# Reordering of the dilated-branch merge between VectorE and ScalarE: exponents computed in their own pair's trip

A Trainium2 kernel in raw Bass, reviewed for correctness before it was run.

## The reference

~~~python
import jax, jax.numpy as jnp
from jax import lax
import numpy as np
D_MODEL = 1024
BATCH = 1
SEQ = 2048
DEPTH = 1
HEAD_DIM = 64
ROPE_THETA = 10000.0
RMS_EPS = 1e-6
NEG_INF = -1e30
DIL_PAIRS = ((128, 1), (512, 4), (2048, 16))
DIL_HEADS = 4
DIL_TOTAL_HEADS = len(DIL_PAIRS) * DIL_HEADS
DIL_W = DIL_TOTAL_HEADS * HEAD_DIM
DIL_BLOCK = 64
SWA_Q_HEADS = 8
SWA_KV_HEADS = 2
SWA_WINDOW = 128
SWA_BLOCK = 128
SWA_QW = SWA_Q_HEADS * HEAD_DIM
SWA_KVW = SWA_KV_HEADS * HEAD_DIM
N_BRANCHES = 2
IN_SPLITS = tuple(int(v) for v in np.cumsum([DIL_W, DIL_W, DIL_W, SWA_QW, SWA_KVW, SWA_KVW, D_MODEL]))
IN_WIDTH = 3 * DIL_W + SWA_QW + 2 * SWA_KVW + N_BRANCHES * D_MODEL
MOE_GROUPS = 4
EXPERTS_PER_GROUP = 8
N_EXPERTS = MOE_GROUPS * EXPERTS_PER_GROUP
TOP_K = 2
D_EXPERT = 512
MOE_BLOCK = 128
N_MOD = 6
kernel_name = 'hybrid_dilated_swa_hmoe_adaln_encoder'
def rms_norm(x, g):
    x32 = x.astype(jnp.float32)
    y = x32 * lax.rsqrt(jnp.mean(x32 * x32, axis=-1, keepdims=True) + RMS_EPS)
    return y.astype(x.dtype) * g
def rope(t, positions):
    half = HEAD_DIM // 2
    inv_freq = ROPE_THETA ** (-jnp.arange(half, dtype=jnp.float32) * (2.0 / HEAD_DIM))
    ang = positions.astype(jnp.float32)[..., None] * inv_freq
    cos = jnp.cos(ang)[:, :, None, :]
    sin = jnp.sin(ang)[:, :, None, :]
    t32 = t.astype(jnp.float32)
    t1, t2 = t32[..., :half], t32[..., half:]
    return jnp.concatenate([t1 * cos - t2 * sin, t2 * cos + t1 * sin], axis=-1).astype(t.dtype)
def band_attention(q, k, v, window, block, sink=None):
    bt, length, hq, dh = q.shape
    hkv = k.shape[2]
    grp = hq // hkv
    nb = -(-length // block)
    lp = nb * block
    ks = block + 2 * window
    q = jnp.pad(q, ((0, 0), (0, lp - length), (0, 0), (0, 0)))
    kv_pad = ((0, 0), (window, lp - length + window), (0, 0), (0, 0))
    k = jnp.pad(k, kv_pad)
    v = jnp.pad(v, kv_pad)
    slab = jnp.arange(nb)[:, None] * block + jnp.arange(ks)[None, :]
    kb = k[:, slab]
    vb = v[:, slab]
    qb = q.reshape(bt, nb, block, hkv, grp, dh)
    s = jnp.einsum('bnqhgd,bnkhd->bnhgqk', qb, kb, preferred_element_type=jnp.float32) * (dh ** -0.5)
    rel = jnp.arange(ks)[None, :] - window - jnp.arange(block)[:, None]
    kpos = slab - window
    mask = (jnp.abs(rel) <= window)[None] & ((kpos >= 0) & (kpos < length))[:, None, :]
    s = jnp.where(mask[None, :, None, None], s, NEG_INF)
    m = jnp.max(s, axis=-1)
    if sink is not None:
        sk = sink.astype(jnp.float32).reshape(hkv, grp)[None, None, :, :, None]
        m = jnp.maximum(m, sk)
    e = jnp.exp(s - m[..., None])
    denom = jnp.sum(e, axis=-1)
    if sink is not None:
        denom = denom + jnp.exp(sk - m)
    o = jnp.einsum('bnhgqk,bnkhd->bnqhgd', e, vb.astype(jnp.float32))
    o = o / jnp.moveaxis(denom, -1, 2)[..., None]
    o = o.reshape(bt, lp, hq, dh)[:, :length]
    lse = jnp.moveaxis(m + jnp.log(denom), -1, 2).reshape(bt, lp, hq)[:, :length]
    return o.astype(q.dtype), lse
def to_strided(t, d):
    b, s = t.shape[0], t.shape[1]
    t = t.reshape((b, s // d, d) + t.shape[2:])
    t = jnp.swapaxes(t, 1, 2)
    return t.reshape((b * d, s // d) + t.shape[3:])
def from_strided(t, d, batch):
    length = t.shape[1]
    t = t.reshape((batch, d) + t.shape[1:])
    t = jnp.swapaxes(t, 1, 2)
    return t.reshape((batch, length * d) + t.shape[3:])
def dilated_attention(q, k, v):
    batch = q.shape[0]
    outs, lses = [], []
    for g, (w, d) in enumerate(DIL_PAIRS):
        sl = slice(g * DIL_HEADS, (g + 1) * DIL_HEADS)
        o, l = band_attention(to_strided(q[:, :, sl], d), to_strided(k[:, :, sl], d),
                              to_strided(v[:, :, sl], d), w // (2 * d), DIL_BLOCK)
        outs.append(from_strided(o, d, batch))
        lses.append(from_strided(l, d, batch))
    alpha = jax.nn.softmax(jnp.stack(lses), axis=0)
    o = jnp.stack(outs).astype(jnp.float32)
    return jnp.einsum('gbsh,gbshd->bshd', alpha, o).astype(q.dtype)
def token_mixer(h, positions, w_in, sink_logits, w_branch_a, w_branch_b, w_out):
    b, s, _ = h.shape
    p = h @ w_in
    qa, ka, va, qb, kb, vb, ga, gb = jnp.split(p, IN_SPLITS, axis=-1)
    heads = lambda t, n: t.reshape(b, s, n, HEAD_DIM)
    o_a = dilated_attention(rope(heads(qa, DIL_TOTAL_HEADS), positions),
                            rope(heads(ka, DIL_TOTAL_HEADS), positions),
                            heads(va, DIL_TOTAL_HEADS))
    o_b, _ = band_attention(rope(heads(qb, SWA_Q_HEADS), positions),
                            rope(heads(kb, SWA_KV_HEADS), positions),
                            heads(vb, SWA_KV_HEADS), SWA_WINDOW, SWA_BLOCK, sink_logits)
    y_a = o_a.reshape(b, s, -1) @ w_branch_a
    y_b = o_b.reshape(b, s, -1) @ w_branch_b
    merged = jax.nn.sigmoid(ga) * y_a + jax.nn.sigmoid(gb) * y_b
    return merged @ w_out
def hier_moe(h, w_group, b_group, w_route, b_route, w_gate, w_up, w_down):
    b, s, d = h.shape
    n = b * s
    t = h.reshape(n, d)
    glog = (t @ w_group).astype(jnp.float32) + b_group
    gprob = jax.nn.softmax(glog, axis=-1)
    gsel = jnp.argmax(glog, axis=-1)
    gw = jnp.take_along_axis(gprob, gsel[:, None], axis=1)[:, 0]
    elog = ((t @ w_route).astype(jnp.float32) + b_route).reshape(n, MOE_GROUPS, EXPERTS_PER_GROUP)
    elog = jnp.take_along_axis(elog, gsel[:, None, None], axis=1)[:, 0]
    topw, topi = lax.top_k(jax.nn.softmax(elog, axis=-1), TOP_K)
    topw = topw / jnp.sum(topw, axis=-1, keepdims=True) * gw[:, None]
    expert = gsel[:, None] * EXPERTS_PER_GROUP + topi
    a = n * TOP_K
    flat_e = expert.reshape(a).astype(jnp.int32)
    flat_tok = jnp.repeat(jnp.arange(n, dtype=jnp.int32), TOP_K)
    order = jnp.argsort(flat_e, stable=True)
    se = flat_e[order]
    counts = jnp.zeros((N_EXPERTS,), jnp.int32).at[flat_e].add(1)
    starts = jnp.cumsum(counts) - counts
    padded = (counts + MOE_BLOCK - 1) // MOE_BLOCK * MOE_BLOCK
    pend = jnp.cumsum(padded)
    pstarts = pend - padded
    dest_sorted = pstarts[se] + (jnp.arange(a, dtype=jnp.int32) - starts[se])
    dest = jnp.zeros((a,), jnp.int32).at[order].set(dest_sorted)
    rows = (-(-a // MOE_BLOCK) + N_EXPERTS) * MOE_BLOCK
    nblk = rows // MOE_BLOCK
    row_tok = jnp.full((rows,), n, jnp.int32).at[dest].set(flat_tok)
    t_pad = jnp.concatenate([t, jnp.zeros((1, d), t.dtype)], axis=0)
    x_rows = t_pad[row_tok].reshape(nblk, MOE_BLOCK, d)
    blk_e = jnp.clip(jnp.searchsorted(pend, jnp.arange(nblk) * MOE_BLOCK, side='right'), 0, N_EXPERTS - 1)
    def expert_block(args):
        xb, e = args
        return (jax.nn.silu(xb @ w_gate[e]) * (xb @ w_up[e])) @ w_down[e]
    y_rows = lax.map(expert_block, (x_rows, blk_e)).reshape(rows, d)
    picked = y_rows[dest].reshape(n, TOP_K, d)
    out = jnp.einsum('nk,nkd->nd', topw.astype(h.dtype), picked)
    return out.reshape(b, s, d)
def setup_inputs(seed: int = 0) -> dict:
    key = jax.random.key(seed)
    ks = jax.random.split(key, 20)
    f32 = jnp.float32
    nrm = lambda k, shape, fan: jax.random.normal(k, shape, f32) * (fan ** -0.5)
    L, D = DEPTH, D_MODEL
    return {
        'x': jax.random.normal(ks[0], (BATCH, SEQ, D), f32),
        'c': jax.random.normal(ks[1], (BATCH, D), f32),
        'positions': jnp.broadcast_to(jnp.arange(SEQ, dtype=jnp.int32), (BATCH, SEQ)),
        'w_ada': nrm(ks[2], (L, D, N_MOD * D), D),
        'b_ada': 0.02 * jax.random.normal(ks[3], (L, N_MOD * D), f32),
        'g_mix': 1.0 + 0.05 * jax.random.normal(ks[4], (L, D), f32),
        'w_in': nrm(ks[5], (L, D, IN_WIDTH), D),
        'sink_logits': jax.random.normal(ks[6], (L, SWA_Q_HEADS), f32),
        'w_branch_a': nrm(ks[7], (L, DIL_HEADS * HEAD_DIM, D), DIL_HEADS * HEAD_DIM),
        'w_branch_b': nrm(ks[8], (L, SWA_QW, D), SWA_QW),
        'w_out': nrm(ks[9], (L, D, D), D),
        'g_ffn': 1.0 + 0.05 * jax.random.normal(ks[10], (L, D), f32),
        'w_group': nrm(ks[11], (L, D, MOE_GROUPS), D),
        'b_group': 0.01 * jax.random.normal(ks[12], (L, MOE_GROUPS), f32),
        'w_route': nrm(ks[13], (L, D, N_EXPERTS), D),
        'b_route': 0.01 * jax.random.normal(ks[14], (L, N_EXPERTS), f32),
        'w_expert_gate': nrm(ks[15], (L, N_EXPERTS, D, D_EXPERT), D),
        'w_expert_up': nrm(ks[16], (L, N_EXPERTS, D, D_EXPERT), D),
        'w_expert_down': nrm(ks[17], (L, N_EXPERTS, D_EXPERT, D), D_EXPERT),
        'g_final': 1.0 + 0.05 * jax.random.normal(ks[18], (D,), f32),
    }
def reference(x, c, positions, w_ada, b_ada, g_mix, w_in, sink_logits, w_branch_a, w_branch_b,
              w_out, g_ffn, w_group, b_group, w_route, b_route, w_expert_gate, w_expert_up,
              w_expert_down, g_final):
    cs = jax.nn.silu(c)
    for l in range(DEPTH):
        mod = cs @ w_ada[l] + b_ada[l]
        sh1, sc1, gt1, sh2, sc2, gt2 = jnp.split(mod, N_MOD, axis=-1)
        h = rms_norm(x, g_mix[l]) * (1.0 + sc1[:, None]) + sh1[:, None]
        x = x + gt1[:, None] * token_mixer(h, positions, w_in[l], sink_logits[l],
                                           w_branch_a[l], w_branch_b[l], w_out[l])
        h = rms_norm(x, g_ffn[l]) * (1.0 + sc2[:, None]) + sh2[:, None]
        x = x + gt2[:, None] * hier_moe(h, w_group[l], b_group[l], w_route[l], b_route[l],
                                        w_expert_gate[l], w_expert_up[l], w_expert_down[l])
    return rms_norm(x, g_final)
_drawn_inputs = setup_inputs
def setup_inputs(seed=0):
    import zlib
    import numpy as np
    out = dict(_drawn_inputs(seed))
    spreads = {}
    factors = {'sink_logits': 8.0, 'b_group': 3.189, 'b_route': 3.824}
    for name, (base, spread) in spreads.items():
        noise = np.random.default_rng([zlib.crc32(name.encode()), seed]).standard_normal(out[name].shape)
        drawn = base * np.exp(spread * noise) if base else spread * noise
        out[name] = __import__('jax').numpy.asarray(drawn.astype(out[name].dtype))
    for name, factor in factors.items():
        out[name] = (out[name] * factor).astype(out[name].dtype)
    return out
~~~

## The kernel before

This version passed the check below.

Parts that the change does not touch are left out, as marked.

~~~python
import numpy as np
import concourse.bass as bass
from concourse import mybir
from contextlib import ExitStack
F32 = mybir.dt.float32
F32R = mybir.dt.float32r
BF16 = mybir.dt.bfloat16
F16 = mybir.dt.float16
I32 = mybir.dt.int32
ALU = mybir.AluOpType
ACT = mybir.ActivationFunctionType
AX = mybir.AxisListType
ds = bass.ds
P = 128
SEQ = 2048
D = 1024
KD = D // P
TT = SEQ // P
HD = 64
HALF = HD // 2
DILATIONS = (1, 4, 16)
DIL_HEADS = 4
SWA_HEADS = 8
SCALE = HD ** -0.5
EPS = 1e-6
NEG = -1e30
THETA = 10000.0
N_MOD = 6
E = 32
GROUPS = 4
PER_GROUP = E // GROUPS
DE = 512
KE = DE // P
BLK = 128
MAX_BLOCKS = SEQ * 2 // BLK + E
CHUNK = 512
PAD_ROWS = P
ROUND = 4
ROUNDS = SEQ // P // ROUND
NORM_FROM = 4
assert 2 * (N_MOD * D // CHUNK - NORM_FROM) == TT
LAG = ROUND + 1
RING = 6
PIECES = KD + KE
assert PIECES == 2 * RING
MOD_CHUNKS = N_MOD * D // CHUNK
MOD_HALVES = 2 * MOD_CHUNKS
MOD_LOADS = MOD_HALVES // 4
OUT_LOADS = KD // 4
PASSES = 8
PASS_COLS = 384
TILES_PER_GROUP = 2 * TT
PIECE = PASS_COLS // 2
SWA_T0 = 3 * TILES_PER_GROUP
STEPS = 4 * TILES_PER_GROUP
STAT = HD + 2
OUT_K = 6
GATE_COLS = KD * 2 * P + OUT_K * P
CHUNKS = SEQ // CHUNK
# ... lines 60 to 82 left out
def body(nc, A, out, ctx, debug):
    kind = "ExternalOutput" if debug else "Internal"
    def dram(name, shape, dt=F32):
        return nc.dram_tensor(name, shape, dt, kind=kind).ap()
# ... lines 87 to 286 left out
    bank = [ctx.enter_context(nc.psum_tensor(f"bank{i}", [P, 512], F32)) for i in range(3)]
    S_ps = ctx.enter_context(nc.psum_tensor("S_ps", [P, 2, 512], F32))
    E_ps = ctx.enter_context(nc.psum_tensor("E_ps", [P, 2, 512], F32))
    O_ps = ctx.enter_context(nc.psum_tensor("O_ps", [P, 512], F32))
    PS = [bank[0], bank[1], bank[2], S_ps[:, 0, :], S_ps[:, 1, :], E_ps[:, 0, :], E_ps[:, 1, :], O_ps]
    sems = {}
    def sem(name):
        if name not in sems:
            sems[name] = ctx.enter_context(nc.semaphore(name))
# ... lines 296 to 298 left out
    MAGIC = 1.5 * 2.0 ** 23
# ... lines 300 to 351 left out
    def acc_row(t):
        return acc[:, ds(t % (2 * ROUND), 1), :].rearrange("p a n -> p (a n)")
    def pair_loop(eng, pair):
        with eng.Fori(0, TT // 4 - 1) as i:
            for c in range(2):
                pair(i, c, True)
        for c in range(2):
            pair(TT // 4 - 1, c, c == 0)
    def chunk_loops(eng, chunk):
        with eng.Fori(0, CHUNKS // 2 - 1) as i:
# ... lines 362 to 366 left out
    def _(sp):
# ... lines 368 to 411 left out
        def step(T, c, gs, loads):
            g = gs[4]
            if g is not None:
                S = T - 3
# ... lines 416 to 455 left out
        with sp.Fori(0, TT // 4 - 1) as i:
            for c in range(2):
                pair = 2 * i + c
                sp.wait_ge(sem("oa_ready"), pair + 1)
                dilated_in(pair + 2, c)
                sp.wait_ge(sem("oT_done"), 2 * pair + 3)
                windowed_in(pair + 2, c)
                merge_out(pair, c)
        for c in range(2):
            merge_out(TT // 2 - 2 + c, c)
        for c in range(2):
            sp.wait_ge(sem(f"oT_out{c}"), 16 * (TT // 4 + 1))
        def branch_inputs(q, cc):
            sp.dma_start(o_in[cc][:], oT_d[:, :, ds(q * CHUNK, CHUNK)]).then_inc(sem("o_in"), 16)
        def chunk(q, cc, more):
            with sp.Fori(0, KD // 2) as i:
                for c in range(2):
                    for j in range(2):
                        gate_piece((2 * i + c + 1) % KD, j, 2 * (KD * q + 2 * i + c) + j + 1)
            if more:
                sp.wait_ge(sem("gates_done"), KD * q + 2)
                branch_inputs(q + 1, 1 - cc)
# ... lines 478 to 566 left out
        for r in range(ROUND):
            outputs_in(r, r)
        def last_round(q, more):
            for r in range(ROUND):
                t = ROUND * q + r
                if more:
                    sp.wait_ge(sem("acc_ready"), t + 1)
                    outputs_in(t + ROUND, r)
# ... lines 575 to 704 left out
    def _(act):
# ... lines 706 to 711 left out
            act.wait_ge(sem(f"w_in{c}"), 16 * (n // 2 + 1))
            k = weight_row(n)
            raw = w_raw[c][:].rearrange("p (a m) -> p a m", a=1)
            nc.scalar.activation(w_hi[:, ds(k, 1), c * PIECE:(c + 1) * PIECE], raw, ACT.Copy).then_inc(sem("w_hi_ready"), 1)
        def squares(q):
            act.wait_ge(sem(f"x_in{q % 2}"), 16 * (q // 2 + 1))
            wait(act, sem("xT_done"), ROUND * q)
            for r in range(ROUND):
                wait(act, sem("sumsq"), ROUND * q + r)
                nc.scalar.activation(xn[0][:], x_round[q % 2][:, r, :], ACT.Square, accum_out=ssq1[:, r:r + 1]).then_inc(sem("sumsq"), 1)
            act.wait_ge(sem("meansq"), q + 1)
            nc.scalar.activation(rms1[:], ms1[:], ACT.Sqrt).then_inc(sem("rms"), 1)
        def scale_row(t):
            act.wait_ge(sem("rstd"), t // ROUND + 1)
            wait(act, sem("xT_done"), t - 1)
            nc.scalar.activation(xn[t % 2][:], x_round[t // ROUND % 2][:, t % ROUND, :], ACT.Copy, scale=rstd1[:, t % ROUND:t % ROUND + 1]).then_inc(sem("xn_ready"), 1)
        squares(0)
        act.wait_ge(sem("reduced"), 2)
        nc.scalar.activation(sin_t[:], ang[:], ACT.Sin).then_inc(sem("angles_ready"), 1)
        nc.scalar.activation(cos_t[:], turn[:], ACT.Sin).then_inc(sem("angles_ready"), 1)
        for j in range(TT // 2):
            scale_row(2 * j)
            scale_row(2 * j + 1)
            for n in (2 * j, 2 * j + 1):
                raise_piece(n, n % 2)
            if j % 2 == 1 and (j + 1) // 2 < ROUNDS:
                squares((j + 1) // 2)
        act.wait_ge(sem("h_all"), TT)
        act.wait_ge(sem("rows_out"), 16 * (MOD_CHUNKS - NORM_FROM))
        raise_tile(0, 0, 0)
        act.wait_ge(sem("attn_consts"), 1)
        def take_projection(T, c, g):
            act.wait_ge(sem("proj_done"), T + 1)
            wait(act, sem("rot_done"), T)
            t = tile_of(T)
            src = bank[c]
            nq = 256 if g < 3 else 320
            nc.scalar.activation(qk_raw[:, 0:nq], src[:, 0:nq], ACT.Copy)
            if g < 3:
                nc.scalar.activation(v_dil[HD:P, ds(t, 1), :], src[0:HD, 256:384].rearrange("p (a m) -> p a m", a=1), ACT.Copy)
                last = nc.scalar.activation(v_dil[0:HD, ds(t + 1, 1), :], src[HD:P, 256:384].rearrange("p (a m) -> p a m", a=1), ACT.Copy)
            else:
                last = nc.scalar.activation(v_swa[:, ds(t + 1, 1), :], src[:, 320:384].rearrange("p (a m) -> p a m", a=1), ACT.Copy)
            last.then_inc(sem("proj_evicted"), 1)
        def step(T, c, gs, loads):
            if gs[0] is not None:
                raise_tile(T + 1, 1 - c, gs[0])
            if loads and not (isinstance(T, int) and T + TT >= PASSES * TT):
                raise_piece(T + TT, c)
            g2, g3 = gs[3], gs[4]
            def probs_T(u):
                n = unit(g3, T - 3, u)
                act.wait_ge(sem("eT_done"), n + 1)
                w = 256 if g3 < 3 else 384
                src = E_ps[:, 0, :] if g3 < 3 else E_ps[:, :, 0:384]
                if g3 < 3:
                    src = src.rearrange("p (h w) -> p h w", h=2)
                nc.scalar.activation(eT[:, :, 0:w], src, ACT.Copy).then_inc(sem("eT_ready"), 1)
            def exponentials(u):
                n = unit(g2, T - 2, u)
                act.wait_ge(sem("max_ready"), n + 1)
                w = 256 if g2 < 3 else 384
                row = o_row[c][u]
                for h in range(2):
                    last = nc.scalar.activation(e_sb[u][:, h, 0:w], e_sb[u][:, h, 0:w], ACT.Exp, bias=row[:, h, HD:HD + 1],
                                                scale=SCALE, accum_out=row[:, h, HD + 1:HD + 2])
                if g2 == 3:
                    last = nc.scalar.activation(esk[c][u][:], snk[c][u][:], ACT.Exp)
                last.then_inc(sem("exp_done"), 1)
            if g3 is not None:
                probs_T(0)
            if g3 == 3:
                probs_T(1)
            if gs[1] is not None:
                take_projection(T, c, gs[1])
            if g2 is not None:
                for u in units(g2):
                    exponentials(u)
        schedule(act, step)
        def raise_gate(n, c):
            act.wait_ge(sem("gates_done"), n + 1)
            for j in range(2):
                act.wait_ge(sem(f"g_in{j}"), 16 * (n + 1))
                cols = slice(j * (GATE_COLS // 2), (j + 1) * (GATE_COLS // 2))
                nc.scalar.activation(g_hi[c][:, cols], g_raw[j][:], ACT.Copy).then_inc(sem("g_hi_ready"), 1)
        def raise_chunk(q, k, cc):
            nc.scalar.activation(x_hi[cc][:, ds(k, 1), :], hT[:, ds(k, 1), ds(q * CHUNK, CHUNK)], ACT.Copy).then_inc(sem("x_hi_ready"), 1)
        act.wait_ge(sem("o_done"), SWA_T0 + 2 * TILES_PER_GROUP)
        raise_gate(0, 0)
        act.sem_inc(sem("oT_ready"), 2)
        def weights(pair, c):
            act.wait_ge(sem("wg_in"), pair + 1)
            nc.scalar.activation(wg[c][:], wg[c][:], ACT.Exp).then_inc(sem("wg_exp"), 1)
        def merge_pair(i, c, more):
            pair = 2 * i + c
            if more:
                weights(pair + 1, 1 - c)
            raise_chunk(0, pair, 0)
            act.wait_ge(sem(f"oT_out{c}"), 16 * (i + 1))
            for u in range(2):
                act.wait_ge(sem("oT_done"), 2 * pair + u + 2)
                cols = slice(u * P, (u + 1) * P)
                nc.scalar.activation(oT[c][:, 0:2, cols], PS[2 * u][:, 0:2 * P].rearrange("p (k s) -> p k s", k=2), ACT.Copy)
                nc.scalar.activation(oT[c][:, 2:OUT_K, cols], PS[2 * u + 1][:, 0:4 * P].rearrange("p (k s) -> p k s", k=4), ACT.Copy).then_inc(sem("oT_ready"), 1)
        weights(0, 0)
        pair_loop(act, merge_pair)
        def gate_chunk(q, cc, more):
            act.wait_ge(sem("o_in"), 16 * (q + 1))
            nc.scalar.activation(o_hi[cc][:], o_in[cc][:], ACT.Copy).then_inc(sem("o_hi_ready"), 1)
            with act.Fori(0, KD // 2) as i:
                for c in range(2):
                    n = KD * q + 2 * i + c
                    raise_gate(n + 1, 1 - c)
                    act.wait_ge(sem("gates_done"), n + 3)
                    for j in range(2):
                        last = nc.scalar.activation(sig[:, j, :], PS[4 * c + j][:], ACT.Sigmoid)
                    last.then_inc(sem("sig_ready"), 1)
                    if more:
                        raise_chunk(q + 1, 2 * i + c, 1 - cc)
                    act.wait_ge(sem("merged"), n + 1)
                    act.dma_start(mT_d[:, ds(2 * i + c, 1), ds(q * CHUNK, CHUNK)], mg[c][:].rearrange("p (a s) -> p a s", a=1)).then_inc(sem(f"mT_out{c}"), 16)
        for c in range(2):
            act.sem_inc(sem(f"mT_out{c}"), 16)
        chunk_loops(act, gate_chunk)
        def high_out(k):
            act.wait_ge(sem(f"slot_in{k % 4}"), 16 * (MOD_LOADS + k // 4 + 1))
            nc.scalar.activation(wo_hi[:, k, :], wo_raw[k % 4][:], ACT.Copy).then_inc(sem("wo_hi_ready"), 1)
        high_out(0)
        def high_tile(t, c, i):
            act.wait_ge(sem(f"m_in{c}"), 16 * (i + 1))
            wait(act, sem("y_done"), t - 1)
            nc.scalar.activation(m_hi[c][:], m_in[c][:], ACT.Copy).then_inc(sem("m_hi_ready"), 1)
        def norm_tile(t, c):
            act.wait_ge(sem("x1_ready"), t + 1)
            nc.scalar.activation(sq2[:], x1[c][:], ACT.Square, accum_out=st2[:, 0:1]).then_inc(sem("sumsq"), 1)
            act.wait_ge(sem("meansq"), ROUNDS + t + 1)
            nc.scalar.activation(st2[:, 2:3], st2[:, 1:2], ACT.Sqrt).then_inc(sem("rms"), 1)
        def evict_tile(t):
            act.wait_ge(sem("h2T_done"), t + 1)
            for j in range(2):
                last = nc.scalar.activation(h2T[:, 4 * j:4 * j + 4, :], PS[4 + j][:].rearrange("p (k s) -> p k s", k=4), ACT.Copy)
            last.then_inc(sem("h2T_ready"), 1)
        high_tile(0, 0, 0)
        for k in range(1, KD):
            high_out(k)
        high_tile(1, 1, 0)
        norm_tile(0, 0)
        high_tile(2, 0, 1)
        evict_tile(0)
        norm_tile(1, 1)
        def out_pair(i, more):
            for c in range(2):
                t = 2 * i + c
                if c == 0 or more:
                    high_tile(t + 1, 1 - c, i + c)
                evict_tile(t - 1)
                norm_tile(t, c)
        with act.Fori(1, TT // 2 - 1) as i:
            out_pair(i, True)
        out_pair(TT // 2 - 1, False)
        evict_tile(TT - 1)
        for n, t in enumerate((gex, ratio)):
            act.wait_ge(sem("differences"), n + 1)
            nc.scalar.activation(t[:], t[:], ACT.Exp).then_inc(sem("exponentials"), 1)
        def gate_up_high(e, k, slot, count):
            act.wait_ge(sem(f"ring_in{slot}"), count)
            nc.scalar.activation(gu[:, ds(gu_row(e, 0, k), 1), :], w_in[slot][:].rearrange("p (a n) -> p a n", a=1), ACT.Copy).then_inc(sem("gu_hi_ready"), 1)
        def next_expert_high(g, e):
            wait(act, sem("gu_done"), g)
            for j in range(KD):
                gate_up_high(e + 1, j, j % RING, ring_count(e, j))
        def down_high(g, e, extra=0):
            wait(act, sem("down_done"), g)
            for k in range(KE):
                slot = (KD + k) % RING
                act.wait_ge(sem(f"ring_in{slot}"), ring_count(e, KD + k) - extra)
                nc.scalar.activation(dn_hi[:, k, :], w_in[slot][:], ACT.Copy).then_inc(sem("dn_hi_ready"), 1)
        def rows_T(g):
            act.wait_ge(sem("xgT_done"), g + 1)
            if not isinstance(g, int) or g > 0:
                act.wait_ge(sem("gu_done"), g)
            for j in range(2):
                last = nc.scalar.activation(x_hiT[:, 4 * j:4 * j + 4, :], PS[2 + j][:].rearrange("p (k s) -> p k s", k=4), ACT.Copy)
            last.then_inc(sem("xT_high"), 1)
        def rows_out(g):
            act.wait_ge(sem("down_done"), g + 1)
            act.wait_ge(sem("y_free"), g + 1)
            for j in range(2):
                last = nc.scalar.activation(y_sb[:, j * 512:(j + 1) * 512], PS[4 + j][:], ACT.Copy)
            last.then_inc(sem("y_ready"), 1)
        def block(g):
            act.wait_ge(sem("gu_done"), g + 1)
            wait(act, sem("hT_done"), g)
# ... lines 905 to 940 left out
        def roots(q):
            act.wait_ge(sem("meansq"), ROUNDS + TT + q + 1)
            nc.scalar.activation(rms3[:], ms3[:], ACT.Sqrt).then_inc(sem("rms"), 1)
        def last_round(q, more):
            for r in range(ROUND):
                if r < ROUND - 1:
                    weigh(q, r + 1)
                elif more:
                    weigh(q + 1, 0)
                if r == 0 and not (isinstance(q, int) and q == 0):
# ... lines 951 to 963 left out
    def _(dve):
# ... lines 965 to 1024 left out
        def rotary(S, g):
            row = tile_of(S) + (0 if g == 3 else TT * g)
            nh = 4 if g < 3 else 5
            dve.wait_ge(sem("proj_evicted"), S + 1)
            wait(dve, sem("qkT_done"), S)
            cos_b = cos_t[:, ds(row, 1), :].broadcast_to([P, 2 * nh, HALF])
            sin_b = sin_t[:, ds(row, 1), :].broadcast_to([P, nh, HALF])
            raw = qk_raw[:, 0:nh * HD]
            r4 = raw.rearrange("p (h m) -> p h m", h=nh)
            tmp4 = qk_tmp[:, 0:nh * HD].rearrange("p (h m) -> p h m", h=nh)
            nc.vector.tensor_tensor(qk_rot[:, 0:nh * HD].rearrange("p (h m) -> p h m", m=HALF), raw.rearrange("p (h m) -> p h m", m=HALF), cos_b, ALU.mult)
            nc.vector.scalar_tensor_tensor(tmp4[:, :, 0:HALF], r4[:, :, HALF:HD], -1.0, sin_b, ALU.mult, ALU.mult)
            nc.vector.tensor_tensor(tmp4[:, :, HALF:HD], r4[:, :, 0:HALF], sin_b, ALU.mult).then_inc(sem("rot_parts"), 1)
            dve.wait_ge(sem("rot_parts"), S + 1)
            nc.vector.tensor_tensor(qk_rot[:, 0:nh * HD], qk_rot[:, 0:nh * HD], qk_tmp[:, 0:nh * HD], ALU.add).then_inc(sem("rot_done"), 1)
        def step(T, c, gs, loads):
            g1, g2, g3 = gs[2], gs[3], gs[4]
            if g1 is not None:
                S = T - 1
                if g1 < 3:
                    rotary(S, g1)
                dve.wait_ge(sem("qkT_done"), S + 1)
                t = tile_of(S)
                q = qst[1 - c]
                tb = bank[2]
                for pair in range(1 if g1 < 3 else 2):
                    nc.vector.tensor_copy(q[0:HD, 2 * pair, :], tb[0:HD, pair * P:(pair + 1) * P])
                    nc.vector.tensor_copy(q[HD:P, 2 * pair + 1, :], tb[HD:P, pair * P:(pair + 1) * P])
                if g1 < 3:
                    last = nc.vector.tensor_copy(kT_dil[:, ds(HD + t * P, P)], tb[:, P:2 * P])
                else:
                    nc.vector.tensor_copy(kT_swa[0:HD, ds(P + t * P, P)], tb[0:HD, 2 * P:3 * P])
                    last = nc.vector.tensor_copy(kT_swa[HD:P, ds(P + t * P, P)], tb[0:HD, 2 * P:3 * P])
                last.then_inc(sem("qk_ready"), 1)
            for u in (0, 1):
                if g2 is not None and u in units(g2):
                    S = T - 2
                    n = unit(g2, S, u)
                    dve.wait_ge(sem("s_done"), n + 1)
                    w = 256 if g2 < 3 else 384
                    e = e_sb[u][:, :, 0:w]
                    if g2 < 3:
                        src = S_ps[:, 0, :].rearrange("p (h w) -> p h w", h=2)
                        mk = mask_dil
                    else:
                        src, mk = S_ps[:, :, 0:384], mask_swa
                    m = mk[:, ds(mask_index(g2, tile_of(S)), 1), :].broadcast_to([P, 2, w])
                    nc.vector.tensor_tensor(e, src, m, ALU.add).then_inc(sem("masked"), 1)
                    if g2 == 3 and u == 1 and gs[1] is not None:
                        rotary(T, 3)
                    dve.wait_ge(sem("masked"), n + 1)
                    wait(dve, sem("max_ready"), n)
                    nc.vector.tensor_reduce(mx[:], e, AX.X, ALU.max).then_inc(sem("maxed"), 1)
                    dve.wait_ge(sem("maxed"), n + 1)
                    wait(dve, sem(f"o_out{c}{u}"), 8 * (S - c) if u == 0 else 8 * (S - c) - 8 * SWA_T0)
                    negm = o_row[c][u][:, :, HD:HD + 1].rearrange("p h a -> p (h a)")
                    if g2 < 3:
                        nc.vector.tensor_scalar(negm, mx[:], -SCALE, None, ALU.mult).then_inc(sem("max_ready"), 1)
                    else:
                        head = ((S // TT) % 2) * 4 + 2 * u
                        nc.vector.scalar_tensor_tensor(negm, mx[:], -SCALE, nsink[:, ds(head, 2)], ALU.mult, ALU.min).then_inc(sem("nm_step"), 1)
                        dve.wait_ge(sem("nm_step"), n - SWA_T0 + 1)
                        nc.vector.tensor_tensor(snk[c][u][:], negm, sink_bc[:, ds(head, 2)], ALU.add).then_inc(sem("max_ready"), 1)
                if g3 is not None and u in units(g3):
                    S = T - 3
                    n = unit(g3, S, u)
                    row = o_row[1 - c][u]
                    dve.wait_ge(sem("pv_done"), n + 1)
                    src = O_ps[:, 0:P].rearrange("p (h m) -> p h m", h=2)
                    if g3 < 3:
                        nc.vector.tensor_copy(row[:, :, 0:HD], src).then_inc(sem("o_done"), 1)
                    else:
                        den = row[:, :, HD + 1:HD + 2].rearrange("p h a -> p (h a)")
                        nc.vector.tensor_tensor(rden[:], den, esk[1 - c][u][:], ALU.add).then_inc(sem("den_step"), 1)
                        dve.wait_ge(sem("den_step"), 2 * (n - SWA_T0) + 1)
                        nc.vector.reciprocal(rden[:], rden[:]).then_inc(sem("den_step"), 1)
                        dve.wait_ge(sem("den_step"), 2 * (n - SWA_T0) + 2)
                        rb = rden[:].rearrange("p (h a) -> p h a", a=1).broadcast_to([P, 2, HD])
                        nc.vector.tensor_tensor(row[:, :, 0:HD], src, rb, ALU.mult).then_inc(sem("o_done"), 1)
            if gs[1] == 3 and g2 != 3:
                rotary(T, 3)
        schedule(dve, step)
        def lower_chunk(q, k, cc):
            dve.wait_ge(sem("x_hi_ready"), KD * q + k + 1)
            at = (slice(None), ds(k, 1), ds(q * CHUNK, CHUNK))
            nc.vector.tensor_tensor(hT_lo[at], hT[at], x_hi[cc][:, ds(k, 1), :].bitcast(F32), ALU.subtract).then_inc(sem("x_lo_ready"), 1)
        def merge_link(ins, n):
            ins.then_inc(sem("merge_step"), 1)
            dve.wait_ge(sem("merge_step"), n)
        def views(c):
            rows = od[c][:].rearrange("p u g (h m) -> p u g h m", m=STAT)
            negm = rows[:, :, :, :, HD:HD + 1].rearrange("p u g h a -> p u g (h a)")
            den = rows[:, :, :, :, HD + 1:HD + 2].rearrange("p u g h a -> p u g (h a)")
            return rows, negm, den
        per_h = lambda t3: t3[:].rearrange("p u (a h) -> p u a h", a=1).broadcast_to([P, 2, 3, DIL_HEADS])
        def exponents(pair, i, c, n):
            _, negm, _ = views(c)
            dve.wait_ge(sem(f"od_in{c}"), 48 * (i + 1))
            merge_link(nc.vector.tensor_tensor(nmin[:], negm[:, :, 0, :], negm[:, :, 1, :], ALU.min), n + 1)
            merge_link(nc.vector.tensor_tensor(nmin[:], nmin[:], negm[:, :, 2, :], ALU.min), n + 2)
            nc.vector.tensor_tensor(wg[c][:], per_h(nmin), negm, ALU.subtract).then_inc(sem("wg_in"), 1)
        def merge_pair(i, c, more):
            pair = 2 * i + c
            n = 8 * pair + 2
            dve.wait_ge(sem("wg_in"), pair + 1)
            if more:
                exponents(pair + 1, i + c, 1 - c, n)
                n = n + 2
            lower_chunk(0, pair, 0)
            rows, _, den = views(c)
            dve.wait_ge(sem("wg_exp"), pair + 1)
            merge_link(nc.vector.tensor_tensor(wden[:], wg[c][:], den, ALU.mult), n + 1)
            merge_link(nc.vector.tensor_reduce(dsum[:], wden[:].rearrange("p u g h -> p u h g"), AX.X, ALU.add), n + 2)
            merge_link(nc.vector.reciprocal(dsum[:], dsum[:]), n + 3)
            merge_link(nc.vector.tensor_tensor(wg[c][:], wg[c][:], per_h(dsum), ALU.mult), n + 4)
            flat_wg = wg[c][:].rearrange("p u g (h a) -> p (u g h) a", a=1).broadcast_to([P, 2 * 3 * DIL_HEADS, HD])
            merge_link(nc.vector.tensor_tensor(wsum[:].rearrange("p u g (h m) -> p (u g h) m", m=HD), rows.rearrange("p u g h m -> p (u g h) m")[:, :, 0:HD], flat_wg, ALU.mult), n + 5)
            merge_link(nc.vector.tensor_tensor(wsum[:, :, 0, :], wsum[:, :, 0, :], wsum[:, :, 1, :], ALU.add), n + 6)
            dve.wait_ge(sem("oT_done"), 2 * pair + 1)
            nc.vector.tensor_tensor(oa[:], wsum[:, :, 0, :], wsum[:, :, 2, :], ALU.add).then_inc(sem("oa_ready"), 1)
        exponents(0, 0, 0, 0)
        pair_loop(dve, merge_pair)
        dve.sem_inc(sem("gated"), 2)
        def gate_chunk(q, cc, more):
            dve.wait_ge(sem("o_hi_ready"), q + 1)
            nc.vector.tensor_tensor(o_lo[cc][:], o_in[cc][:], o_hi[cc][:].bitcast(F32), ALU.subtract).then_inc(sem("o_lo_ready"), 1)
            with dve.Fori(0, KD // 2) as i:
                for c in range(2):
                    n = KD * q + 2 * i + c
                    dve.wait_ge(sem("sig_ready"), n + 1)
                    dve.wait_ge(sem(f"mT_out{c}"), 16 * ((KD // 2) * q + i + 1))
                    nc.vector.tensor_tensor(sig[:, 0, :], sig[:, 0, :], PS[4 * c + 2][:], ALU.mult)
                    nc.vector.tensor_tensor(sig[:, 1, :], sig[:, 1, :], PS[4 * c + 3][:], ALU.mult).then_inc(sem("gated"), 1)
                    dve.wait_ge(sem("gated"), n + 3)
                    nc.vector.tensor_tensor(mg[c][:], sig[:, 0, :], sig[:, 1, :], ALU.add).then_inc(sem("merged"), 1)
                    if more:
                        lower_chunk(q + 1, 2 * i + c, 1 - cc)
        chunk_loops(dve, gate_chunk)
        for k in range(KD):
            dve.wait_ge(sem("wo_hi_ready"), k + 1)
            nc.vector.tensor_tensor(wo_lo[:, k, :], wo_raw[k % 4][:], wo_hi[:, k, :].bitcast(F32), ALU.subtract).then_inc(sem("wo_lo_ready"), 1)
        dve.wait_ge(sem("rows_in"), 64)
        def residual(t, c, i):
            dve.wait_ge(sem("y_done"), t + 1)
            wait(dve, sem(f"x1_out{c}"), 32 * i)
            for j in range(2):
                last = nc.vector.tensor_tensor(x1[c][:, j * 512:(j + 1) * 512], PS[2 * c + j][:], gt1b[:, j * 512:(j + 1) * 512], ALU.mult)
            last.then_inc(sem("y_evicted"), 1)
            dve.wait_ge(sem("y_evicted"), t + 1)
            dve.wait_ge(sem(f"x_in{c}"), 16 * (ROUNDS // 2 + i + 1))
            nc.vector.tensor_tensor(x1[c][:], x1[c][:], x_in[c][:], ALU.add).then_inc(sem("x1_ready"), 1)
            dve.wait_ge(sem("sumsq"), 1 * TT + t + 1)
            nc.vector.tensor_scalar(st2[:, 1:2], st2[:, 0:1], 1.0 / D, EPS, ALU.mult, ALU.add).then_inc(sem("meansq"), 1)
            dve.wait_ge(sem("rms"), ROUNDS + t + 1)
            nc.vector.reciprocal(st2[:, 3:4], st2[:, 2:3]).then_inc(sem("rstd"), 1)
            dve.wait_ge(sem("rstd"), ROUNDS + t + 1)
            nc.vector.scalar_tensor_tensor(h2[c][:], x1[c][:], st2[:, 3:4], A2b[:], ALU.mult, ALU.mult).then_inc(sem("h2_scaled"), 1)
            dve.wait_ge(sem("h2_scaled"), t + 1)
            nc.vector.tensor_tensor(h2[c][:], h2[c][:], B2b[:], ALU.add).then_inc(sem("h2_ready"), 1)
        def take_logits(t):
            dve.wait_ge(sem("logits_done"), t + 1)
            nc.vector.tensor_copy(logits[:, ds(t, 1), :], PS[6][:, 0:GROUPS + E].rearrange("p (a n) -> p a n", a=1)).then_inc(sem("logits_ready"), 1)
        residual(0, 0, 0)
        residual(1, 1, 0)
        with dve.Fori(1, TT // 2) as i:
            for c in range(2):
                take_logits(2 * i + c - 2)
                residual(2 * i + c, c, i)
        take_logits(TT - 2)
        take_logits(TT - 1)
        dve.wait_ge(sem("rows_in"), 80)
        dve.wait_ge(sem("route_consts"), 1)
        dve.wait_ge(sem("dve_chain"), ch.n)
        rb = r_bias[:].rearrange("p (a n) -> p a n", a=1).broadcast_to([P, TT, GROUPS + E])
        link(nc.vector.tensor_tensor(logits[:], logits[:], rb, ALU.add))
        gl = logits[:, :, 0:GROUPS]
        def wide(ap, n):
            return ap[:].broadcast_to([P, TT, n])
        def first_best(vals, n, best, eq, idx, oh_out):
            link(nc.vector.tensor_reduce(best[:].rearrange("p t a -> p (t a)"), vals, AX.X, ALU.max))
            link(nc.vector.tensor_tensor(eq[:], vals, wide(best, n), ALU.is_equal))
            link(nc.vector.scalar_tensor_tensor(eq[:], eq[:], -float(n), iota_e[:, :, 0:n], ALU.mult, ALU.add))
            link(nc.vector.tensor_reduce(idx[:].rearrange("p t a -> p (t a)"), eq[:], AX.X, ALU.min))
            link(nc.vector.tensor_tensor(oh_out[:], eq[:], wide(idx, n), ALU.is_equal))
        first_best(gl, GROUPS, gmax, geq, gidx, gsel)
        nc.vector.tensor_tensor(gex[:], gl, wide(gmax, GROUPS), ALU.subtract).then_inc(sem("differences"), 1)
        link(nc.vector.tensor_scalar(gsel[:], gsel[:], -NEG, NEG, ALU.mult, ALU.add))
        pen = gsel[:].rearrange("p t (g a) -> p (t g) a", a=1).broadcast_to([P, TT * GROUPS, PER_GROUP])
        link(nc.vector.tensor_copy(el[:], logits[:, :, GROUPS:]))
        el3 = el[:].rearrange("p t (g a) -> p (t g) a", a=PER_GROUP)
        link(nc.vector.tensor_tensor(el3, el3, pen, ALU.add))
        first_best(el[:], E, top[0], eeq, eidx, oh[0])
        link(nc.vector.scalar_tensor_tensor(el[:], oh[0][:], 2 * NEG, el[:], ALU.mult, ALU.add))
        first_best(el[:], E, top[1], eeq, eidx, oh[1])
        nc.vector.tensor_tensor(ratio[:], top[1][:], top[0][:], ALU.subtract).then_inc(sem("differences"), 1)
        nc.vector.tensor_tensor(both[:], oh[0][:], oh[1][:], ALU.add).then_inc(sem("both_ready"), 1)
        dve.wait_ge(sem("exponentials"), 1)
        link(nc.vector.tensor_reduce(gsum[:].rearrange("p t a -> p (t a)"), gex[:], AX.X, ALU.add))
        dve.wait_ge(sem("exponentials"), 2)
        link(nc.vector.tensor_scalar(rinv[:], ratio[:], 1.0, None, ALU.add))
        link(nc.vector.tensor_tensor(rinv[:], rinv[:], gsum[:], ALU.mult))
        link(nc.vector.reciprocal(pair_w[:, :, 0:1], rinv[:]))
        link(nc.vector.tensor_tensor(pair_w[:, :, 1:2], pair_w[:, :, 0:1], ratio[:], ALU.mult))
        dve.wait_ge(sem("ranks_done"), 1)
        link(nc.vector.tensor_scalar(cnt_i[:], PS[1][:, 0:E], float(BLK - 1), None, ALU.add))
        link(nc.vector.tensor_scalar(cnt_i[:], cnt_i[:], 7, None, ALU.logical_shift_right))
        link(nc.vector.tensor_copy(nblk[:], cnt_i[:]))
        link(nc.vector.tensor_scalar(nblk[:], nblk[:], 1.0, None, ALU.max))
        link(nc.vector.memset(cnt[:], 1.0))
        link(nc.vector.tensor_tensor_scan(pend[:], cnt[:], nblk[:], 0.0, ALU.mult, ALU.add))
        link(nc.vector.tensor_copy(ends[:], pend[0:1, :]))
        link(nc.vector.tensor_tensor(pbase[:], pend[:], nblk[:], ALU.subtract))
        link(nc.vector.tensor_scalar(pbase[:], pbase[:], float(BLK), None, ALU.mult))
        pe_b = pend[:].rearrange("p (a e) -> p a e", a=1).broadcast_to([P, MAX_BLOCKS, E])
        ib_b = iota_b[:].rearrange("p (b a) -> p b a", a=1).broadcast_to([P, MAX_BLOCKS, E])
        link(nc.vector.tensor_tensor(cmp_e[:], pe_b, ib_b, ALU.is_le))
# ... lines 1241 to 1356 left out
    def _(pe):
# ... lines 1358 to 1397 left out
        def step(T, c, gs, loads):
# ... lines 1399 to 1418 left out
            for u in (0, 1):
# ... lines 1420 to 1427 left out
                if g2 is not None and u in units(g2):
                    S = T - 2
# ... lines 1430 to 1447 left out
                if g3 is not None and u in units(g3):
                    S = T - 3
# ... lines 1450 to 1463 left out
        with pe.Fori(0, TT // 4) as i:
            for c in range(2):
                for u in range(2):
                    pair = 2 * i + c
                    pe.wait_ge(sem("oa_ready"), pair + 1)
                    pe.wait_ge(sem("oT_ready"), 2 * pair + u + 1)
                    for k in range(2):
                        nc.tensor.transpose(PS[2 * u][:, k * P:(k + 1) * P], oa[:, u, k * P:(k + 1) * P], ident[:])
# ... lines 1472 to 1475 left out
        pe.wait_ge(sem("oT_ready"), TT + 2)
        def gate_chunk(q, cc, more):
            with pe.Fori(0, KD // 2) as i:
                for c in range(2):
# ... lines 1480 to 1540 left out
        M = both[:].rearrange("p t e -> p (t e)")
# ... lines 1542 to 1603 left out
def kernel(**inputs):
# ... lines 1605 to 1629 left out
    for n, v in laid.items():
        arrays[f"in_{n}"] = v = _np.ascontiguousarray(v)
        A[n] = nc.dram_tensor(f"in_{n}", v.shape, _mybir.dt.from_np(v.dtype), kind="ExternalInput").ap()
    out = nc.dram_tensor("out_0", (1, SEQ, D), _mybir.dt.float32, kind="ExternalOutput").ap()
# ... lines 1634 to 1637 left out
~~~

## The change

The merge of the three dilated groups computed the exponents of pair `p + 1` inside the trip of pair `p`, with a prologue for pair 0. The new version computes each pair's exponents at the head of its own trip on VectorE, so the prologue, the look-ahead arguments and one wait disappear. ScalarE still takes the exponential one pair ahead in its own program. It now raises the activation chunk first, so VectorE can split that chunk while the exponential is pending.

~~~diff
--- before.py
+++ after.py
@@ -803,11 +803,11 @@
             act.wait_ge(sem("wg_in"), pair + 1)
             nc.scalar.activation(wg[c][:], wg[c][:], ACT.Exp).then_inc(sem("wg_exp"), 1)
         def merge_pair(i, c, more):
             pair = 2 * i + c
+            raise_chunk(0, pair, 0)
             if more:
                 weights(pair + 1, 1 - c)
-            raise_chunk(0, pair, 0)
             act.wait_ge(sem(f"oT_out{c}"), 16 * (i + 1))
             for u in range(2):
                 act.wait_ge(sem("oT_done"), 2 * pair + u + 2)
                 cols = slice(u * P, (u + 1) * P)
@@ -1116,21 +1116,18 @@
             negm = rows[:, :, :, :, HD:HD + 1].rearrange("p u g h a -> p u g (h a)")
             den = rows[:, :, :, :, HD + 1:HD + 2].rearrange("p u g h a -> p u g (h a)")
             return rows, negm, den
         per_h = lambda t3: t3[:].rearrange("p u (a h) -> p u a h", a=1).broadcast_to([P, 2, 3, DIL_HEADS])
-        def exponents(pair, i, c, n):
+        def exponents(i, c, n):
             _, negm, _ = views(c)
             dve.wait_ge(sem(f"od_in{c}"), 48 * (i + 1))
             merge_link(nc.vector.tensor_tensor(nmin[:], negm[:, :, 0, :], negm[:, :, 1, :], ALU.min), n + 1)
             merge_link(nc.vector.tensor_tensor(nmin[:], nmin[:], negm[:, :, 2, :], ALU.min), n + 2)
             nc.vector.tensor_tensor(wg[c][:], per_h(nmin), negm, ALU.subtract).then_inc(sem("wg_in"), 1)
         def merge_pair(i, c, more):
             pair = 2 * i + c
             n = 8 * pair + 2
-            dve.wait_ge(sem("wg_in"), pair + 1)
-            if more:
-                exponents(pair + 1, i + c, 1 - c, n)
-                n = n + 2
+            exponents(i, c, n - 2)
             lower_chunk(0, pair, 0)
             rows, _, den = views(c)
             dve.wait_ge(sem("wg_exp"), pair + 1)
             merge_link(nc.vector.tensor_tensor(wden[:], wg[c][:], den, ALU.mult), n + 1)
@@ -1141,9 +1138,8 @@
             merge_link(nc.vector.tensor_tensor(wsum[:].rearrange("p u g (h m) -> p (u g h) m", m=HD), rows.rearrange("p u g h m -> p (u g h) m")[:, :, 0:HD], flat_wg, ALU.mult), n + 5)
             merge_link(nc.vector.tensor_tensor(wsum[:, :, 0, :], wsum[:, :, 0, :], wsum[:, :, 1, :], ALU.add), n + 6)
             dve.wait_ge(sem("oT_done"), 2 * pair + 1)
             nc.vector.tensor_tensor(oa[:], wsum[:, :, 0, :], wsum[:, :, 2, :], ALU.add).then_inc(sem("oa_ready"), 1)
-        exponents(0, 0, 0, 0)
         pair_loop(dve, merge_pair)
         dve.sem_inc(sem("gated"), 2)
         def gate_chunk(q, cc, more):
             dve.wait_ge(sem("o_hi_ready"), q + 1)
~~~

## The check

The check is the build for the chip, then a run in the instruction-level simulator with its race detector on. The run must end, and the outputs must be finite and agree with the reference within bounds. The ways it can end:

A. it passes
B. a data race: two accesses to the same memory (SBUF, PSUM or DRAM) that nothing orders, a PSUM bank conflict among them
C. a semaphore race: a wait that different increments can meet, or an increment or clear that is not ordered with a wait and can change what the wait sees
D. deadlock or hang: instructions wait on each other for ever, whether the build finds the cycle, the simulator stops, or the run times out
E. NaN or inf turns up in an output or on the way
F. wrong values: finite, but they differ from the reference by more than the check allows
G. a read of memory that was never written or still holds another tile's data, or an access out of bounds
H. the build refuses the kernel: no space, an operand or instruction that the hardware rules do not allow, or a check of the builder such as low-precision accumulation
I. the chip stops the program with an error

## The review, before the run

**Deadlock between ScalarE and VectorE (highest risk).** In trip p, ScalarE now runs `raise_chunk(0, pair, 0)`, then `weights(pair + 1, 1 - c)`, which waits for `wg_in >= p + 2`. That increment comes from VectorE's `exponents` at the head of trip p+1, so VectorE must first finish trip p. VectorE's waits in trip p on other engines are these:
- `od_in{c}`: treated below.
- `x_hi_ready >= p + 1`: `raise_chunk` gives it, and it now stands before the blocking `weights`. In the old order this would have been a cycle.
- `wg_exp >= p + 1`: given by `weights(p)` in ScalarE's trip p-1, or by `weights(0, 0)` before the loop.
- `oT_done >= 2p + 1`: TensorE's second transpose of pair p-1. ScalarE already waited for it in trip p-1 with `2 * pair + u + 2` at u = 1.

Trip 0: `exponents(0)` makes `wg_in` 1. ScalarE exponentiates, then raises chunk 0. VectorE finishes, sets `oa_ready` to 1, enters trip 1 and makes `wg_in` 2. ScalarE continues to the transposes of pair 0, which need `oa_ready >= 1` and the initial `oT_ready` of 2. No cycle.

**Loads through SP.** `exponents` for p+1 needs `dilated_in(p + 1)`, which SP issues in its trip p-1 after `oa_ready >= p`. Before that, SP needs `merge_out(p - 2)`, which depends on ScalarE's trip p-2. When ScalarE blocks in trip p, trip p-1 is complete, so SP can reach this load. Nothing there depends on ScalarE's remaining work in trip p.

**Last trip.** `pair_loop` gives pairs 0 to 5 in the loop, then 6 with `more` true and 7 with `more` false. ScalarE runs `weights` for 0 and then 1 to 7, eight in all. VectorE runs `exponents` eight times. The counts match.

**`merge_step` counts.** With n = 8p + 2, `exponents(i, c, n - 2)` waits for 8p+1 and 8p+2. The six links after it wait for 8p+3 to 8p+8. The next trip begins at 8p+9. The total is 64, as before (2 + 7·8 + 6).

**`od_in` values.** Pair 2i + c waits for `od_in{c} >= 48 * (i + 1)`. The old look-ahead call used `i + c` and `1 - c` for pair p+1, which is the same value.

**The removed wait on `wg_in`.** The Trainium skill's VectorE page says the pipeline drain does not make a same-engine read after a write safe, so this deserves a check. VectorE reads `wg[c]` only after `wg_exp >= p + 1`, which ScalarE raises after waiting for `wg_in >= p + 1`. The same chain orders the subtract's read of `nmin` before the next trip overwrites it.

**`wg[c]` reuse.** `exponents` for pair p overwrites the buffer of pair p-2. Its last reader, the `wsum` multiply, was waited on through link n+5. ScalarE's in-place exponential for p-2 came earlier still.

**`od[c]` reuse.** All reads of pair p, now including `negm`, precede `oa_ready` p+1, which gates `dilated_in(p + 2, c)`.

**`x_hi`, `hT_lo`.** Each trip writes its own row k = p; `lower_chunk` still waits for `x_hi_ready`. Chunk 0 may now be raised after `wg_in >= 1` instead of 2. What is lost in trip 0 is the order after the loads into `od[1]` and `ob[1]` and after `exponents` of pair 1, which writes `nmin` and `wg[1]`; odd trips lose the same for `od[0]`, `ob[0]` and `wg[0]`. All compute of the attention phase is already covered by `act.wait_ge(sem("o_done"), ...)`. Only storage that `x_hi` or `hT_lo` shares with `od`, `ob`, `nmin` or `wg` could matter, and the allocation lines are not shown.

**PSUM.** Banks 0 to 3 are still handed over by `oT_done` and `oT_ready`; TensorE's final `TT + 2` = 18 equals 2 + 16.

**Build and numerics.** The same instructions run on the same shapes; `n - 2` is ordinary loop-variable arithmetic, as in `2 * i + c - 2`. No other caller of `exponents` is visible. The cost is lost overlap only.

Least trusted: ScalarE's wait inside `weights(pair + 1, 1 - c)`, which now spans a whole VectorE trip. The trace above closes it.

A 93%, B 2%, C 1%, D 3%, E 0.2%, F 0.4%, G 0.2%, H 0.1%, I 0.1%.

Forecast: A

## The result

The version passed the check.

## An earlier try

An earlier version of this change deadlocked:

~~~text
DeadlockException: Deadlock detected!
simulate(): machine quiescent with 7 timeline(s) still parked — deadlock:
  core 0 I-12557: parked on SemWait { wait: SyncWait { sync_type: semaphore, id: 128, ant_name: Some("oa_ready"), wait_mode: sem_ge_reg, wait_value: None, wait_reg: Some("SP_tmp_955") }, receive_overhead_ns: 0 }
  core 0 I-12710: parked on DeviceAcquire { device: Engine { engine: Activation, component: WAIT_STAGE }, role: OTHER, parts: DeviceParts { mask: 65535, mode: 0 } }
  core 0 I-12823: parked on SemWait { wait: SyncWait { sync_type: semaphore, id: 202, ant_name: Some("x_hi_ready"), wait_mode: sem_ge_reg, wait_value: None, wait_reg: Some("DVE_tmp_6489") }, receive_overhead_ns: 11 }
  core 0 I-12998: parked on SemWait { wait: SyncWait { sync_type: semaphore, id: 128, ant_name: Some("oa_ready"), wait_mode: sem_ge_reg, wait_value: None, wait_reg: Some("PE_tmp_10945") }, receive_overhead_ns: 12 }
  core 0 I-2273: parked on SemWait { wait: SyncWait { sync_type: semaphore, id: 172, ant_name: Some("g_hi_ready"), wait_mode: sem_ge_reg, wait_value: None, wait_reg: Some("Pool_tmp_2270") }, receive_overhead_ns: 35 }
[cut]
~~~

From that version to this one:

~~~diff
--- before.py
+++ after.py
@@ -798,21 +798,21 @@
             nc.scalar.activation(x_hi[cc][:, ds(k, 1), :], hT[:, ds(k, 1), ds(q * CHUNK, CHUNK)], ACT.Copy).then_inc(sem("x_hi_ready"), 1)
         act.wait_ge(sem("o_done"), SWA_T0 + 2 * TILES_PER_GROUP)
         raise_gate(0, 0)
         act.sem_inc(sem("oT_ready"), 2)
         def weights(pair, c):
             act.wait_ge(sem("wg_in"), pair + 1)
             nc.scalar.activation(wg[c][:], wg[c][:], ACT.Exp).then_inc(sem("wg_exp"), 1)
         def merge_pair(i, c, more):
             pair = 2 * i + c
+            raise_chunk(0, pair, 0)
             if more:
                 weights(pair + 1, 1 - c)
-            raise_chunk(0, pair, 0)
             act.wait_ge(sem(f"oT_out{c}"), 16 * (i + 1))
             for u in range(2):
                 act.wait_ge(sem("oT_done"), 2 * pair + u + 2)
                 cols = slice(u * P, (u + 1) * P)
                 nc.scalar.activation(oT[c][:, 0:2, cols], PS[2 * u][:, 0:2 * P].rearrange("p (k s) -> p k s", k=2), ACT.Copy)
                 nc.scalar.activation(oT[c][:, 2:OUT_K, cols], PS[2 * u + 1][:, 0:4 * P].rearrange("p (k s) -> p k s", k=4), ACT.Copy).then_inc(sem("oT_ready"), 1)
         weights(0, 0)
         pair_loop(act, merge_pair)
         def gate_chunk(q, cc, more):
~~~

## Which parts matter

Each of these was run through the same check:

- the change without its part at lines 807 to 809 (from `if more:`) of the kernel before: deadlocked ("DeadlockException: Deadlock detected! / simulate(): machine quiescent with 7 timeline(s) still parked — deadlock: /   core 0 I-12557: parked on SemWait { wait: SyncWait { sync_type: semaphore, id: 128, ant_name: Some("oa_ready"), wait_mode: sem_ge_reg, wait_value: None, wait_reg: Some("SP_tmp_955") }, receive_overhead_ns: 0 }")

## Why

**What decides it.** In trip p, ScalarE's program order is now `raise_chunk(0, pair, 0)`, then `weights(pair + 1, 1 - c)`, then the `oT_out` and `oT_done` waits. VectorE's order is `exponents(i, c, n - 2)`, `lower_chunk(0, pair, 0)`, the wait on `wg_exp`, six links, then `oa_ready`.

`weights(pair + 1, ...)` waits for `wg_in >= p + 2`. VectorE gives that only at the head of trip p+1, so all of its trip p must finish first. Trip p needs `x_hi_ready >= p + 1`, which ScalarE has already issued. It also needs `wg_exp >= p + 1`, which comes from the previous trip or from `weights(0, 0)`.

**The slip that breaks it.** The earlier try kept `weights` before `raise_chunk`. In ScalarE's order the waiter on `wg_in` then stands before the holder of `x_hi_ready`. In VectorE's order the waiter on `x_hi_ready` in trip p stands before the `exponents` of trip p+1, the holder of `wg_in`.

By the code this closes in trip 0. ScalarE waits for `wg_in` 2, VectorE waits for `x_hi_ready` 1, and neither increment can be issued.

The run shows VectorE parked on `x_hi_ready` and SP and TensorE on `oa_ready`, which VectorE issues later in the trip. The only difference between that try and the passing version is the swap. The run without the part at lines 807 to 809 deadlocked as well, with the same first parked line.

In the kernel before, the old ScalarE order was harmless. VectorE ran `exponents(pair + 1, ...)` before `lower_chunk`, so `wg_in` reached p + 2 without needing trip p's chunk.

**Other places, from the code.**
- `merge_step`: with `n = 8 * pair + 2`, `exponents` waits for 8p+1 and 8p+2, and the links wait for 8p+3 to 8p+8. Passing `n` instead of `n - 2` would wait for 8p+3 after one new increment, and VectorE would hang (not run).
- `wg_in`: eight `exponents` calls meet `weights` for pairs 0 to 7, since pair 6 has `more` true and pair 7 false. Keeping the prologue call as well would have counted pair 0 twice (not run).
- `od_in{c}`: pair 2i + c waits for `48 * (i + 1)`, its own load. Keeping the look-ahead's `i + c` for the own pair would make odd trips wait for a later load (not run).
- `wg[c]` and `nmin`: the removed `wg_in` wait is covered. `wg_exp >= p + 1` is issued after ScalarE waited for `wg_in >= p + 1`, so the subtract has completed before VectorE reads `wg[c]` or next overwrites `nmin`.
- `od[c]`: the reads of pair p, now including `negm`, precede `oa_ready` p + 1, which gates `dilated_in(pair + 2, c)`.

**What the evidence does not settle.** The printed deadlock text is cut and gives ScalarE only as parked on a `DeviceAcquire` of its wait stage. Its wait on `wg_in` is read from the code. Wait values sit in registers, so the trip is not printed either. The places in the list were tested only by the whole version passing.

## On a chip

Nothing shown ran on a chip, so the cost of ScalarE now waiting across most of a VectorE trip is unmeasured. The Trainium skill's VectorE page says the drain does not protect a same-engine read after a write; in the changed code each such read follows a `merge_link` wait or the `wg_exp` wait, which rests on the code.

## The review in hindsight

The forecast was right, and the deciding step was placing ScalarE's wait for `wg_in >= p + 2` against VectorE's waits in trip p. The review said of `x_hi_ready`: "In the old order this would have been a cycle." The earlier try and the run with that part left out both deadlocked, which confirms it.

It also closed the removed `wg_in` wait by following `wg_exp` back to it, and worked out the `merge_step` and `od_in` numbers.

One small flaw: "The cost is lost overlap only" is stated as fact, though no timing is shown.

## What to carry to other kernels

When a producer moves from one trip ahead into its own trip, look for consumers on other engines that still wait one trip ahead. For each such wait, list what that engine issues after it, and check that the producer's engine needs none of it, directly or through another engine, before it reaches the next trip. In the runs above, the order of two ScalarE calls in one trip made the difference between a deadlock and a pass.
